# A change to a kernel

A Trainium2 kernel in raw Bass. Each change is traced through the code before it is run; then its result is given, and at the end why.

## The inputs

From the reference program:

~~~python
D_MODEL = 1024
BATCH = 1
SEQ = 256
DEPTH = 2
RWKV_HEADS = 8
RWKV_HEAD_DIM = 64
RWKV_WIDTH = RWKV_HEADS * RWKV_HEAD_DIM
DECAY_LORA = 64
AAA_LORA = 64
GATE_LORA = 128
RWKV_GN_EPS = 64e-5
RWKV_COLS = 3 * RWKV_WIDTH + DECAY_LORA + AAA_LORA + GATE_LORA
CONF_WIDTH = 256
CONF_CONV_WIDTH = 31
CONF_COLS = 2 * CONF_WIDTH
SHORT_WIDTH = 256
SHORT_CONV_WIDTH = 3
SHORT_COLS = 3 * SHORT_WIDTH
N_BRANCHES = 3
GATE_COLS = N_BRANCHES * D_MODEL
IN_COLS = RWKV_COLS + CONF_COLS + SHORT_COLS + GATE_COLS
D_FF = 2816
N_EXPERTS = 8
TOP_K = 2
EXPERT_FF = 2816
MOE_BLOCK = 256
LN_EPS = 1e-5
HEAD_DIM = 64
ROPE_THETA = 10000.0
EPS = 1e-6
NEG = -1e30
D_FF_2 = 4 * D_MODEL
N_MEM = 256
MEM_HEADS = 4
NSA_HEADS = 12
NSA_KV_HEADS = 3
NSA_GQA = NSA_HEADS // NSA_KV_HEADS
CMP_BLOCK = 32
CMP_STRIDE = 16
CMP_HIDDEN = 256
SEL_BLOCK = 64
SEL_TOPK = 16
WINDOW = 512
NSA_Q_BLOCK = 32
SEL_FORCE = 1e9
DIL_PATTERNS = ((128, 1), (512, 4), (2048, 16))
N_DIL_GROUPS = 3
DIL_SLOTS = 8
def setup_inputs(seed=0):
    out = dict(first_inputs(seed))
    for name, value in second_inputs(seed + 1).items():
        if name != "x":
            out[name + "_2"] = value
    return out
def setup_inputs(seed=0):
    import zlib
    import numpy as np
    out = dict(_drawn_inputs(seed))
    spreads = {}
    factors = {'rwkv_w2': 8.0,
     'rwkv_a0': 3.416,
     'rwkv_k_k': 8.0,
     'rwkv_k_a': 7.968,
     'rwkv_ln_g': 5.531,
     'rwkv_ln_b': 8.0,
     'conf_dw_b': 3.36,
     'conf_ln_g': 8.0,
     'conf_ln_b': 4.34,
     'attn_norm_2': 3.041,
     'mem_norm_2': 8.0,
     'mem_q_norm_2': 8.0,
     'mem_k_norm_2': 8.0,
     'a_q_norm_2': 6.576,
     'a_k_norm_2': 7.262,
     'a_cmp_b1_2': 8.0,
     'a_cmp_b2_2': 8.0,
     'kv_norm_2': 4.416,
     'kv_k_norm_2': 8.0,
     'b_q_norm_2': 8.0}
    for name, (base, spread) in spreads.items():
        noise = np.random.default_rng([zlib.crc32(name.encode()), seed]).standard_normal(out[name].shape)
        drawn = base * np.exp(spread * noise) if base else spread * noise
        out[name] = __import__('jax').numpy.asarray(drawn.astype(out[name].dtype))
    for name, factor in factors.items():
        out[name] = (out[name] * factor).astype(out[name].dtype)
    return out
~~~

## The kernel

This version passes the check below. Parts that the changes do not touch are left out, as marked.

~~~python
from contextlib import ExitStack
import concourse.bass as bass
from concourse import mybir
import numpy as np
F32 = mybir.dt.float32
F32R = mybir.dt.float32r
I32 = mybir.dt.int32
ALU = mybir.AluOpType
ACT = mybir.ActivationFunctionType
AX = mybir.AxisListType
P = 128
D = 1024
T = 256
TT = T // P
KB = D // P
# ... lines 16 to 22 left out
CHUNK = 64
# ... lines 24 to 28 left out
N_EXPERTS = 8
TOP_K = 2
D_FF = 2816
D_FF_2 = 4096
FCH = 256
CAP = 128
ITEMS = N_EXPERTS + (TOP_K * T) // (CAP + 1)
# ... lines 36 to 52 left out
PANEL = 2048
RING = 3
PC = PANEL // KB
PR = PANEL // D
class Fields:
    def __init__(self, *sizes):
        self.at, self.n = {}, 0
        for name, n in sizes:
            self.at[name] = (self.n, n)
            self.n += n
# ... lines 63 to 75 left out
CONST = Fields(("ident", P), ("ones", P), ("heads", P), ("tri", 2 * P), ("unit_mask", 4 * P), ("inv_mask", 3 * P),
# ... lines 77 to 80 left out
def shape_constants():
# ... lines 82 to 88 left out
    up, up_eq, low = same(CHUNK) & (i < j), same(CHUNK) & (i <= j), same(CHUNK) & (i > j)
# ... lines 90 to 116 left out
def chunk_panels(n, parts):
    order = []
    for step in range(n + 1):
        if step < n:
            order += [(p, step) for p in parts[:-1]]
        if step:
            order.append((parts[-1], step - 1))
    return order
# ... lines 125 to 127 left out
GROUP_FILL = (2, 1, 1, 1, 1, 1, 1, 0, 0)
CHUNK_FILL = (1, 1, 0)
def gates_done(tt, n, step, in_chunk):
    whole = 2 * sum(GROUP_FILL) + 2 * sum(CHUNK_FILL)
    done = tt * whole + (2 * sum(GROUP_FILL) + n * sum(CHUNK_FILL) + sum(CHUNK_FILL[:step + 1]) if in_chunk else
# ... lines 133 to 145 stand in the diff
            order += [("a_in", 0, n) for n in range(9)] + [("cmp", 0, n) for n in range(4)]
            order += [("a_out", 0, n) for n in range(4)]
        else:
            order += [("kv", 1, n) for n in range(4)] + [("b_in", 1, n) for n in range(7)]
            order += [("b_out", 1, n) for n in range(3)]
        order += [(p, l, n) for p, n in chunk_panels(D_FF_2 // FCH, ("mlp_up", "mlp_down"))]
    return order
ORDER = panel_order()
N_PANELS = len(ORDER)
FF_CHUNKS = D_FF // FCH
# ... lines 156 to 163 stand in the diff
    def next(self, name):
        self.count[name] = self.count.get(name, 0) + 1
        return self.count[name]
class PanelReader:
    def __init__(self, pe, ring, landed, used):
        self.pe, self.ring, self.landed, self.used = pe, ring, landed, used
        self.n, self.first, self.give_back = 0, 0, False
    def take(self, turn=0, per_turn=0):
        slot, fill = (self.first + self.n) % RING, self.n // RING + 1
        self.pe.wait_ge(self.landed[slot], (turn * (per_turn // RING) + fill) * 16)
        self.held = self.ring[:, self.step(), :]
        return self.held
    def step(self):
        slot = (self.first + self.n) % RING
        self.give_back = self.n > 0
        self.n += 1
        return slot
# ... lines 181 to 185 left out
        self.first, self.landed, self.used = (self.n + self.first) % RING, landed, used
        self.n, self.give_back = 0, False
    def mm(self, out, lhsT, rhs, start, stop):
        ins = self.pe.matmul(out, lhsT, rhs, start=start, stop=stop)
        if self.give_back:
            ins.then_inc(self.used, 1)
            self.give_back = False
        return ins
SIGNALS = """
panel_used_2 consts_in params_in ln_rows_in mem_in x_in out_stored panel_used cleared
dve_step act_step
x_turned xT_dve xT_act
proj_out proj_read shifted
lora_in lora_z lora_a lora_g decay_in aaa gate_lora
cum_mm decays kk_sq kk_mm kk_norm features bonus_in bonus_mm
turn_mm turned_dve turned_act unit_mm masks inv_mm inv_dve inv_act rhs_mm rhs u_mm u state_mm state o_mm o_read
# ... lines 202 to 208 stand in the diff
""".split()
def program(nc, weights, consts, attn_consts, cols, mids, rows, ln_rows, x, mem, out):
    ctx = ExitStack()
    with ctx:
        def sb(name, *shape, stack=ctx, dtype=F32):
            return stack.enter_context(nc.sbuf_tensor(name, [P, *shape], dtype))
# ... lines 215 to 221 stand in the diff
                plain = sb(name, *shape, stack=first)
            return plain, sb(name + "_lo", *shape, stack=stack, dtype=F32R)
        ring, ring_lo = twice_named("ring", RING, PANEL)
        x_tm = sb("x_tm", TT, D)
        xT, xT_lo = twice_named("xT", KB, T)
        cst = sb("cst", CONST.n)
# ... lines 228 to 232 left out
        ident = cst[:, CONST["ident"]]
# ... lines 234 to 277 left out
        sg_tok = kt
        yT = p_in
        mixT = sh[:, 0:KB, :]
        conv_sq = gb
        mixer.close()
# ... lines 283 to 288 stand in the diff
        ring_hi = sb("ring_hi", RING, PANEL, stack=split, dtype=F32R)
        xT_hi = sb("xT_hi", KB, T, stack=split, dtype=F32R)
        hT_hi = sb("hT_hi", 3, 2, T, stack=split, dtype=F32R)
        moe = ExitStack()
        E = N_EXPERTS
        rt = sb("rt", 6, E * E, stack=moe)
        moe_w = sb("moe_w", TT, E, stack=moe)
        moe_pos = sb("moe_pos", TT, E, stack=moe)
        tiles = sb("tiles", 4, E, stack=moe)
        in_item = sb("in_item", 4, (ITEMS + 1) * E, stack=moe)
        item_pos = sb("item_pos", TT, ITEMS + 1, stack=moe)
        item_w = sb("item_w", TT, ITEMS + 1, stack=moe)
        table = sb("table", ITEMS + 2, stack=moe)
        table_i = moe.enter_context(nc.sbuf_tensor("table_i", [P, ITEMS + 2], I32))
# ... lines 303 to 309 stand in the diff
        moe.close()
        split.close()
        attn = ExitStack()
        xn = sb("xn", TT, D, stack=attn)
        proj = sb("proj", TT, 11 * PC, stack=attn)
# ... lines 315 to 381 left out
            if kind == "mem":
                return mem_kv[:, l, k, (MEM_HEADS + h) * HEAD:(MEM_HEADS + h + 1) * HEAD]
            a = 512 + h * HEAD if kind == "dil" else {"sel": 1344, "win": 1728}[kind] + h // NSA_R * HEAD
            return proj[:, k, a:a + HEAD]
        def mlp_signals(kind):
# ... lines 387 to 400 stand in the diff
            sp.dma_start(x_tm[:], x.rearrange("(t p) d -> p t d", p=P)).then_inc(S["x_in"], 16)
            sp.dma_start(cst[:], consts).then_inc(S["consts_in"], 16)
            for i in range(RING):
                sp.dma_start(ring[:, i, :], weights[i]).then_inc(landed[i], 16)
            rounds = BEFORE_MOE // RING - 1
            with sp.Fori(0, rounds) as turn:
                for i in range(RING):
                    sp.wait_ge(S["panel_used"], turn * RING + (i + 1))
                    sp.dma_start(ring[:, i, :], weights[bass.ds(turn * RING + (RING + i), 1)].rearrange("a p n -> p (a n)")
                                 ).then_inc(landed[i], 16)
            for n in range((rounds + 1) * RING, BEFORE_MOE):
                sp.wait_ge(S["panel_used"], n - RING + 1)
                sp.dma_start(ring[:, n % RING, :], weights[n]).then_inc(landed[n % RING], 16)
            sp.wait_ge(S["items_ready"], 1)
            n_items = sp.value_load(table_i[0:1, 0:1], min_val=N_EXPERTS, max_val=ITEMS)
            with sp.Fori(0, n_items) as item:
# ... lines 417 to 424 stand in the diff
                slot = (BEFORE_MOE + i) % RING
                sp.wait_ge(S["panel_used"], n_items * PER_ITEM + (BEFORE_MOE + i - RING + 1))
                sp.dma_start(ring[:, slot, :], weights[AFTER_MOE + i]).then_inc(landed_2[slot], 16)
            rounds = (N_PANELS - AFTER_MOE) // RING - 1
            with sp.Fori(0, rounds) as turn:
                for i in range(RING):
                    slot = (BEFORE_MOE + i) % RING
                    sp.wait_ge(S["panel_used_2"], turn * RING + (i + 1))
                    sp.dma_start(ring[:, slot, :], weights[bass.ds(turn * RING + (AFTER_MOE + RING + i), 1)]
                                 .rearrange("a p n -> p (a n)")).then_inc(landed_2[slot], 16)
            for n in range((rounds + 1) * RING, N_PANELS - AFTER_MOE):
                slot = (BEFORE_MOE + n) % RING
                sp.wait_ge(S["panel_used_2"], n - RING + 1)
                sp.dma_start(ring[:, slot, :], weights[AFTER_MOE + n]).then_inc(landed_2[slot], 16)
            sp.wait_ge(S["y_read_2"], DEPTH)
            sp.dma_start(out.rearrange("(t p) d -> p t d", p=P), x_tm[:]).then_inc(S["out_stored"], 16)
            sp.wait_ge(S["out_stored"], 16)
        @block.tensor
        def _(pe):
            panels = PanelReader(pe, ring, landed, S["panel_used"])
            mm = panels.mm
# ... lines 446 to 467 left out
            def mixer_pe(l):
                quarters = [(j, q) for j in range(12, 24) for q in range(4)]
                def fill(n):
                    for _ in range(min(n, len(quarters))):
                        project(l, *quarters.pop(0))
# ... lines 473 to 523 left out
                for tt in range(TT):
                    tok = slice(tt * P, (tt + 1) * P)
                    for hg in range(2):
# ... lines 527 to 533 left out
                        for i in range(4):
                            c, lo = (4 * hg + i) // 2, HEAD * (i % 2)
# ... lines 536 to 550 left out
                        def part(t):
# ... lines 552 to 596 left out
                    for half in range(2):
# ... lines 598 to 618 left out
                        for h in range(RH):
                            c, lo = h // 2, HEAD * (h % 2)
# ... lines 621 to 628 left out
                        if q % 4 < 3:
                            for h in range(RH):
                                c, lo = h // 2, HEAD * (h % 2)
# ... lines 632 to 671 left out
            def rows_out(n_panels, lhs, done):
                for n in range(n_panels):
                    w = panels.take()
                    for i in range(PR):
                        kb = n * PR + i
# ... lines 677 to 681 left out
            def mm3(out, lhsT, rhs, start, stop):
                mm(out, lhsT[0], rhs[0], start=start, stop=False)
                pe.matmul(out, lhsT[0], rhs[1], start=False, stop=False)
                return pe.matmul(out, lhsT[1], rhs[0], start=False, stop=stop)
            def mlp_pe(kind, n_chunks, base, per_step, n_split, n_x):
# ... lines 687 to 689 left out
                def split_panel(turn, per_turn):
                    pe.wait_ge(S["split"], turn * per_turn + (n_split + panels.n - n0 + 1))
                    slot = panels.step()
                    return ring_hi[:, slot, :], ring_lo[:, slot, :]
                def first(i, slot, turn=0, per_turn=0, x_waits=False):
                    for g in range(2 if gated else 1):
                        w = split_panel(turn, per_turn)
                        b = bank[(2 * slot + g) if gated else slot]
                        for m in range(2):
                            for kb in range(KB):
                                if x_waits and g == 0 and m == 0 and kb % 2 == 0:
                                    pe.wait_ge(S["x_split"], 4 * n_x + kb // 2 + 1)
                                ins = mm3(b[:, m * T:(m + 1) * T], [t[:, kb * PC + m * P:][:, 0:P] for t in w], (xT_hi[:, kb, :], xT_lo[:, kb, :]),
                                          start=(kb == 0), stop=(kb == KB - 1))
                    ins.then_inc(sems["up"], 1)
                def last(i, slot, turn=0, per_turn=0, start=False, stop=False):
                    w = split_panel(turn, per_turn)
                    pe.wait_ge(sems["h"], i + 1)
                    for m in range(2):
                        for tt in range(TT):
                            h_ = [t[:, slot, m, tt * P:(tt + 1) * P] for t in (hT_hi, hT_lo)]
                            for h in range(2):
                                ins = mm3(bank[4 + 2 * tt + h][:], h_, [t[:, m * D + h * 512:][:, 0:512] for t in w],
                                          start=(start and m == 0), stop=(stop and m == 1))
                    ins.then_inc(sems["y"], 1)
                first(base, 0, x_waits=True)
# ... lines 716 to 720 left out
                turns = (n_chunks - lead) // per_step
                with pe.Fori(0, turns) as turn:
                    for s in range(lead, lead + per_step):
                        first(turn * per_step + (base + s), s % nb, turn, per_turn)
                        last(turn * per_step + (base + s - 1), (s - 1) % nb, turn, per_turn)
# ... lines 726 to 787 stand in the diff
                    if n >= 2:
                        pe.wait_ge(S["attn_read"], n - 1)
                    for tt in range(TT):
                        for kb in range(KB):
                            ins = mm(bank[4 + n % 2][:, tt * PC:(tt + 1) * PC], src[:, kb, tt * P:(tt + 1) * P],
                                     w[:, kb * PC:(kb + 1) * PC], start=(kb == 0), stop=(kb == KB - 1))
# ... lines 794 to 863 left out
            def attend(l):
# ... lines 865 to 900 left out
                def with_values(n):
# ... lines 902 to 907 left out
                    for i, (_, tt, k) in enumerate(parts):
                        at = 0 if tile is not None else tt * HEAD
                        first = i == 0 or parts[i - 1][1] != tt
                        last = i == len(parts) - 1 or parts[i + 1][1] != tt
# ... lines 912 to 990 left out
        def _(act):
            made = Made()
            def copy_xT(n, gain=None, bias=None):
                for i, b in enumerate((1, 3)):
                    act.wait_ge(S["x_turned"], 4 * n + b + 1)
                    for kk_ in range(2):
                        f = 2 * b + kk_
                        ins = act.activation(xT[:, f, :], bank[b][:, kk_ * T:(kk_ + 1) * T], ACT.Copy if bias is None else ACT.Identity,
                                             scale=1.0 if gain is None else c1(gain, f), bias=0.0 if bias is None else c1(bias, f))
# ... lines 1000 to 1031 left out
            def mixer_act(l):
                gate = list(range(12, 24))
# ... lines 1034 to 1081 left out
                for tt in range(TT):
# ... lines 1083 to 1091 left out
                    for half in range(2):
# ... lines 1093 to 1095 left out
                        lo = (2 * tt + half) * CHUNK
                        act.activation(oT[:, :, lo:lo + CHUNK], bank[5][:, 0:NC * CHUNK].rearrange("p (c t) -> p c t", c=NC),
                                       ACT.Copy).then_inc(S["o_read"], 1)
# ... lines 1099 to 1101 left out
                for n in range(2):
                    ins = act.activation(kk[:, 2 * n:2 * n + 2, :], bank[4 + n][:].rearrange("p (m t) -> p m t", m=2), ACT.Sqrt,
                                         scale=1.0 / HEAD, bias=eps("gn_eps"))
# ... lines 1105 to 1107 left out
                act.activation(conf_s[:, 0, :], bank[7][:, 0:T], ACT.Sqrt, scale=1.0 / CONF, bias=eps("ln_eps")).then_inc(S["conf_std"], 1)
# ... lines 1109 to 1119 left out
            def mlp_act(kind, n_chunks, base, per_step):
# ... lines 1121 to 1123 left out
                def chunk(i, slot, early):
                    act.wait_ge(sems["up"], i + 1)
# ... lines 1126 to 1128 left out
                    act.activation(gate_s[:, slot, :, :], b[:].rearrange("p (m t) -> p m t", m=2), func).then_inc(sems["out"], 1)
                lead = nb + (n_chunks - nb) % per_step
                for s in range(lead):
                    chunk(base + s, s % nb, s < nb)
                with act.Fori(0, (n_chunks - lead) // per_step) as turn:
                    for s in range(lead, lead + per_step):
                        chunk(turn * per_step + (base + s), s % nb, False)
# ... lines 1136 to 1158 stand in the diff
                elif n == 2:
                    act.wait_ge(S["y_read_2"], 1)
                else:
                    act.wait_ge(S["x_done"], 1 + n // 2)
                for tt in range(TT):
                    ins = act.activation(scr[:, tt, 0:D], src[:, tt, :], ACT.Square, accum_out=rs[:, tt:tt + 1])
                ins.then_inc(S["act_step"], 1)
                act.wait_ge(S["act_step"], made.next("act_step"))
                act.activation(rs[:, 2:2 + TT], rs[:, 0:TT], ACT.Sqrt, scale=1.0 / D, bias=eps("rms_eps")).then_inc(S["rms_std"], 1)
                act.wait_ge(S["rms_std"], made.next("rms_std"))
            def copy_tokens(l, dst, n_panels, n0):
                for j in range(n_panels):
                    n = n0 + j
                    act.wait_ge(S["attn_proj"], l * PANELS_ATTN[0] + n + 1)
                    act.activation(dst[:, :, j * PC:(j + 1) * PC], bank[4 + (l * PANELS_ATTN[0] + n) % 2][:].rearrange("p (t c) -> p t c", t=TT),
                                   ACT.Copy).then_inc(S["attn_read"], 1)
# ... lines 1175 to 1178 left out
            def head_std(l, i):
                at, size = set_stats(l, i)
                act.wait_ge(S["rms_ss"], l * N_SETS[0] + i + 1)
                act.activation(rs[:, at:at + size], rs[:, at:at + size], ACT.Sqrt, scale=1.0 / HEAD, bias=eps("rms_eps")).then_inc(S["qk_std"], 1)
# ... lines 1183 to 1277 left out
            for l in range(DEPTH):
# ... lines 1279 to 1283 left out
                else:
# ... lines 1285 to 1297 left out
                    for m in range(DEPTH):
                        for f in range(KB):
                            ins = act.activation(memT[m][:, f, :], bank[(2, 3, 6, 7)[f // 2]][:, f % 2 * T:][:, 0:T], ACT.Copy,
                                                 scale=c1(f"mem_norm{m}", f))
# ... lines 1302 to 1307 left out
        def _(dve):
# ... lines 1309 to 1533 left out
            def route():
# ... lines 1535 to 1573 left out
                count, items, start, end = (tiles[:, i, :] for i in range(4))
                copy(count, bank[1][:, TT * E:(TT + 1) * E]).then_inc(S["dve_step"], 1)
                dve.wait_ge(S["dve_step"], made.next("dve_step"))
                ts_(items, count, CAP + 0.5, 1.0, ALU.is_gt, ALU.add).then_inc(S["dve_step"], 1)
# ... lines 1578 to 1590 left out
                count = cst[:, CONST["count"]]
# ... lines 1592 to 1595 left out
                tt_(skip, number, start.unsqueeze(1).to_broadcast([P, n, E]), ALU.subtract).then_inc(S["dve_step"], 1)
# ... lines 1597 to 1599 left out
                tt_(work, its, count[:, 0:E].unsqueeze(1).to_broadcast([P, n, E]), ALU.mult).then_inc(S["dve_step"], 1)
# ... lines 1601 to 1603 left out
                copy(table_i[:], table[:]).then_inc(S["items_ready"], 1)
                dve.wait_ge(S["items_ready"], made.next("items_ready"))
# ... lines 1606 to 1608 left out
                    dve.wait_ge(S["dve_step"], made.next("dve_step"))
                    tt_(late, late, its, ALU.mult)
                    dve.tensor_reduce(item_w[:, tt, :], work, AX.X, ALU.add).then_inc(S["dve_step"], 1)
                    dve.wait_ge(S["dve_step"], made.next("dve_step"))
                    dve.tensor_reduce(item_pos[:, tt, :], late, AX.X, ALU.add).then_inc(S["dve_step"], 1)
                    dve.wait_ge(S["dve_step"], made.next("dve_step"))
# ... lines 1615 to 1647 stand in the diff
                                ts_(one_hot[:, tt, :], count, item_pos[:, tt, bass.ds(item + 1, 1)], None, ALU.is_equal)
# ... lines 1649 to 1665 stand in the diff
                    if b % 2:
                        dve.wait_ge(S["xT_act"], 2 * n + b // 2 + 1)
                    else:
                        dve.wait_ge(S["xT_dve"], 2 * n + b // 2 + 1)
                    copy(xT_hi[:, f, :], xT[:, f, :]).then_inc(S["dve_step"], 1)
                    dve.wait_ge(S["dve_step"], made.next("dve_step"))
                    tt_(xT_lo[:, f, :], xT[:, f, :], xT_hi[:, f, :].bitcast(F32), ALU.subtract).then_inc(S["x_split"], 1)
            def mlp_dve(kind, l, n_chunks, base, per_step, n_split):
# ... lines 1674 to 1678 left out
                def split_panel(turn=0, per_turn=0):
                    n = n0 + done[0]
                    slot = (first_slot + n) % RING
                    done[0] += 1
                    dve.wait_ge(arrived[slot], (turn * (per_turn // RING) + (n // RING + 1)) * 16)
                    copy(ring_hi[:, slot, :], ring[:, slot, :]).then_inc(S["split_hi"], 1)
                    dve.wait_ge(S["split_hi"], turn * per_turn + (n_split + done[0]))
                    tt_(ring_lo[:, slot, :], ring[:, slot, :], ring_hi[:, slot, :].bitcast(F32), ALU.subtract).then_inc(S["split"], 1)
                def hidden(i, slot, early):
# ... lines 1688 to 1691 left out
                    tt_(hT[:, slot, :, :], gate_s[:, slot, :, :], b[:].rearrange("p (m t) -> p m t", m=2), ALU.mult).then_inc(S["h_made"], 1)
                    dve.wait_ge(S["h_made"], i + h_before)
                    copy(hT_hi[:, slot, :, :], hT[:, slot, :, :]).then_inc(S["h_hi"], 1)
                    dve.wait_ge(S["h_hi"], i + h_before)
                    tt_(hT_lo[:, slot, :, :], hT[:, slot, :, :], hT_hi[:, slot, :, :].bitcast(F32), ALU.subtract).then_inc(sems["h"], 1)
                h_before = 1 if gated else FF_CHUNKS + 1
                per_turn = per_step * (ups + 1)
                def step(i, slot, early, turn=0):
                    split_panel(turn, per_turn)
                    hidden(i, slot, early)
                    for _ in range(ups):
                        split_panel(turn, per_turn)
# ... lines 1704 to 1746 left out
            def norm_heads(l, first, last):
                sets = head_sets(l)
                base = l * N_SETS[0]
                def squares(i):
                    src, n, panels_ = sets[i][0], sets[i][1], sets[i][5]
                    at, _ = set_stats(l, i)
# ... lines 1753 to 1760 left out
                def turn(i):
                    src, n, gain, rotary, place, _ = sets[i]
                    at, size = set_stats(l, i)
                    dve.wait_ge(S["qk_std"], base + i + 1)
                    dve.reciprocal(rs[:, at:at + size], rs[:, at:at + size]).then_inc(S["dve_step"], 1)
                    dve.wait_ge(S["dve_step"], made.next("dve_step"))
                    for tt in range(TT):
                        x3 = src[:, tt, :].rearrange("p (n e) -> p n e", e=HEAD)
                        tt_(x3, x3, rs[:, at + tt * n:at + (tt + 1) * n].unsqueeze(2).to_broadcast([P, n, HEAD]), ALU.mult).then_inc(S["dve_step"], 1)
                        dve.wait_ge(S["dve_step"], made.next("dve_step"))
                        tt_(x3, x3, row[:, gain:gain + HEAD].unsqueeze(1).to_broadcast([P, n, HEAD]), ALU.mult).then_inc(S["dve_step"], 1)
                        dve.wait_ge(S["dve_step"], made.next("dve_step"))
                        if rotary:
                            cos, sin = (atc[:, ATTN[f]].rearrange("p (t e) -> p t e", t=TT)[:, tt, :] for f in ("cos", "sin"))
                            if place is None:
                                d1, d2 = [x3[:, :, 0:32]], [x3[:, :, 32:]]
                            else:
                                d1, d2 = ([twice[:, tt, place:place + n, i, e:e + 32] for i in range(2)] for e in (0, 32))
                            rotate(d1, d2, x3, n, cos, sin).then_inc(S["dve_step"], 1)
                            dve.wait_ge(S["dve_step"], made.next("dve_step"))
# ... lines 1781 to 2021 left out
    moe = [f("moe_w_gate")[0], f("moe_w_up")[0], f("moe_w_down")[0]]
    a_in, a_out, kv, b_in, b_out = f("a_w_in_2")[0], f("a_w_out_2")[0], f("w_kv_shared_2"), f("b_w_in_2")[0], f("b_w_out_2")[0]
    cmp_w1, up, down = f("a_cmp_w1_2")[0], f("w_up_2"), f("w_down_2")
# ... lines 2025 to 2083 left out
~~~

## The check

Each version is built for the chip and then run in the instruction-level simulator with its race detector on. The run must end, and the outputs must be finite and agree with the reference within bounds. A version can fail by a data race, a semaphore race, a deadlock, NaN or inf, wrong values, a read of memory that it has not written, or a refusal by the build. The simulator fills memory that was never written with NaN and refuses most reads of bytes that still belong to an earlier tile.

## Change 1, to the kernel above

~~~diff
--- before.py
+++ after.py
@@ -133,13 +133,22 @@
                          n * sum(GROUP_FILL) + sum(GROUP_FILL[:step + 1]))
     return EARLY_GATES + done // 4
 MEM_PANELS = 2
+def expert_panels(n):
+    order = []
+    for step in range(n + 2):
+        if step < n:
+            order += [("gate", step), ("up", step)]
+        if step >= 2:
+            order.append(("down", step - 2))
+    return order
+EXPERT_ORDER = expert_panels(D_FF // FCH)
 def panel_order():
     order = []
     for l in range(DEPTH):
         order += [("w_in", l, n) for n in IN_ORDER] + [("mix", l, n) for n in range(4)]
         order += [("w_out", l, n) for n in range(4)]
         for e in range(N_EXPERTS if l else 1):
-            order += [(p, l, e * (D_FF // FCH) + n) for p, n in chunk_panels(D_FF // FCH, ("gate", "up", "down"))]
+            order += [(p, l, e * (D_FF // FCH) + n) for p, n in (EXPERT_ORDER if l else chunk_panels(D_FF // FCH, ("gate", "up", "down")))]
     order += [("mem_kv", l, n) for l in range(DEPTH) for n in range(MEM_PANELS)]
     for l in range(DEPTH):
         if l == 0:
@@ -156,8 +165,18 @@
 PER_ITEM = 3 * FF_CHUNKS
 BEFORE_FFN = ORDER.index(("gate", 0, 0))
 BEFORE_MOE = ORDER.index(("gate", 1, 0))
-MOE_SLOTS = [(BEFORE_MOE + i) % RING for i in range(RING)] + [RING + i for i in range(RING)]
 AFTER_MOE = BEFORE_MOE + N_EXPERTS * PER_ITEM
+class Places:
+    def __init__(self, slots, blocks):
+        assert sum(blocks) == PER_ITEM and max(blocks) == slots
+        self.slots, self.of = slots, [i for n in blocks for i in range(n)]
+    def back(self, k):
+        return min(next(d for d in range(1, 2 * PER_ITEM) if self.of[(k - d) % PER_ITEM] == self.of[k]), self.slots)
+    def fill(self, k):
+        return self.of[:k + 1].count(self.of[k]), self.of.count(self.of[k])
+MORE = RING + 1
+RAW = Places(RING + MORE, (7, 7, 7, 6, 6))
+HI = Places(RING + 1, (4, 4, 4, 4, 4, 4, 3, 3, 3))
 class Made:
     def __init__(self):
         self.count = {}
@@ -202,7 +221,8 @@
 gn_mean_mm gn_sq gn_var_mm gn_std branch_a conf_conv conf_mean_mm conf_sq conf_var_mm conf_std branch_b conf_silu branch_c
 mix_mm mixed wout_mm ln_x ln_std ln_z ln_x_done
 router_mm router_w router_exp gu_full act_out h_ready y_full y_read up_full relu_out h_ready_2 y_full_2 y_read_2
-counts_mm items_ready one_hot routed_mm xe_dve xe_act spread split_hi split x_split h_made h_hi e_split_hi e_split e_made e_hi mem_std mem_inv mem_x mem_turned mem_xT y_half y_sb scatter_mm acc_read
+counts_mm items_ready one_hot routed_mm xe_hi xe_lo spread split_hi split x_split h_made h_hi mem_std mem_inv mem_x mem_turned mem_xT
+e_wide e_split e_prod e_turned e_hT_hi y_half y_whole y_sb scatter_mm acc_read
 rms_ss rms_std rms_x attn_proj attn_read qk_std qk_ready turnq_mm turnq_dve turnq_act
 cmp_h_mm cmp_h cmp_o_mm cmp_tb cmp_kv cmp_k_std cmp_k_ready cmp_kT_mm cmp_kT cmp_s_mm cmp_s cmp_e cmp_p cmp_pT_mm cmp_pT cmp_pv_mm cmp_done
 score_mm score_max score_exp pT_mm pT pv_mm pv_read proj2_mm x_done nsa_gates
@@ -215,7 +235,7 @@
         S = {name: ctx.enter_context(nc.semaphore(name)) for name in SIGNALS}
         landed = [ctx.enter_context(nc.semaphore(f"panel_landed{i}")) for i in range(RING)]
         landed_2 = [ctx.enter_context(nc.semaphore(f"panel_landed_2_{i}")) for i in range(RING)]
-        landed_more = [ctx.enter_context(nc.semaphore(f"panel_landed_more_{i}")) for i in range(RING)]
+        landed_more = [ctx.enter_context(nc.semaphore(f"panel_landed_more_{i}")) for i in range(MORE)]
         bank = [ctx.enter_context(nc.psum_tensor(f"bank{i}", [P, 512], F32)) for i in range(8)]
         def twice_named(name, *shape, stack=ctx):
             with ExitStack() as first:
@@ -283,6 +303,9 @@
         mlp = ExitStack()
         gate_s = sb("gate_s", 3, 2, T, stack=mlp)
         hT, hT_lo = twice_named("hT", 3, 2, T, stack=mlp)
+        before_atc = ExitStack()
+        xe_lo = sb("xe_lo", KB, CAP, stack=before_atc, dtype=F32R)
+        before_atc.close()
         atc = sb("atc", ATTN.n, stack=mlp)
         mem_kv = sb("mem_kv", DEPTH, TT, 2 * MEM_HEADS * HEAD, stack=mlp)
         split = ExitStack()
@@ -303,7 +326,7 @@
         one_hot = sb("one_hot", TT, CAP, stack=moe)
         weighted = sb("weighted", TT, CAP, stack=moe)
         spread = sb("spread", TT, P, stack=moe)
-        xeT = sb("xeT", KB, CAP, stack=moe)
+        xe_hi = sb("xe_hi", KB, CAP, stack=moe, dtype=F32R)
         ring_more, ring_more_lo = twice_named("ring_more", RING, PANEL, stack=moe)
         y_sb = sb("y_sb", D, stack=moe)
         acc = sb("acc", TT, D, stack=moe)
@@ -387,14 +410,21 @@
             names = ("gu_full", "act_out", "h_ready", "y_full", "y_read") if kind == "ffn" else \
                 ("up_full", "relu_out", "h_ready_2", "y_full_2", "y_read_2")
             return dict(zip(("up", "out", "h", "y", "read"), (S[n] for n in names)))
+        h_tm = gate_s[:, 2]
         def moe_panel(k, item):
-            slot, fill = MOE_SLOTS[k % len(MOE_SLOTS)], k // len(MOE_SLOTS) + 1
-            per_item = len(range(k % len(MOE_SLOTS), PER_ITEM, len(MOE_SLOTS)))
-            if slot < RING:
+            i = RAW.of[k]
+            fill, per_item = RAW.fill(k)
+            if MORE - 1 <= i < MORE - 1 + RING:
+                slot = (BEFORE_MOE + i - (MORE - 1)) % RING
                 return ring[:, slot, :], ring_lo[:, slot, :], landed[slot], item * per_item + (len(range(slot, BEFORE_MOE, RING)) + fill)
-            return ring_more[:, slot - RING, :], ring_more_lo[:, slot - RING, :], landed_more[slot - RING], item * per_item + fill
+            if i < MORE - 1:
+                return ring_more[:, i, :], ring_more_lo[:, i, :], landed_more[i], item * per_item + fill
+            return xT[:].rearrange("p k t -> p (k t)"), xT_lo[:].rearrange("p k t -> p (k t)"), landed_more[MORE - 1], item * per_item + fill
+        def panel_hi(k):
+            i = HI.of[k]
+            return ring_hi[:, i, :] if i < RING else xT_hi[:].rearrange("p k t -> p (k t)")
         def moe_order(part, chunk):
-            return chunk_panels(FF_CHUNKS, (0, 1, 2)).index((part, chunk))
+            return EXPERT_ORDER.index((part, chunk))
         block = ctx.enter_context(nc.Block())
         @block.sync
         def _(sp):
@@ -417,8 +447,7 @@
                 expert = sp.value_load(table_i[0:1, bass.ds(item + 1, 1)], min_val=0, max_val=N_EXPERTS - 1)
                 for k in range(PER_ITEM):
                     place, _, sem, _ = moe_panel(k, item)
-                    back = len(MOE_SLOTS) if k >= len(MOE_SLOTS) else RING if k < RING else 3 * RING
-                    sp.wait_ge(S["panel_used"], item * PER_ITEM + (BEFORE_MOE + k - back + 1))
+                    sp.wait_ge(S["panel_used"], item * PER_ITEM + (BEFORE_MOE + k - RAW.back(k) + 1))
                     sp.dma_start(place, weights[bass.ds(expert * PER_ITEM + (BEFORE_MOE + k), 1)].rearrange("a p n -> p (a n)")
                                  ).then_inc(sem, 16)
             for i in range(RING):
@@ -726,62 +755,77 @@
                 panels.skip((turns - 1) * per_turn)
                 last(base + n_chunks - 1, (n_chunks - 1) % nb, stop=True)
             def moe_pe():
-                def first(s, item):
-                    for g in range(2):
-                        w, _, sem, n = moe_panel(moe_order(g, s), item)
-                        pe.wait_ge(sem, n * 16)
-                        panels.step()
-                        for m in range(2):
-                            o = bank[s % 2][:, (2 * g + m) * CAP:][:, 0:CAP]
-                            for kb in range(KB):
-                                ins = mm(o, w[:, kb * PC + m * P:][:, 0:P], xeT[:, kb, :], start=(kb == 0), stop=(kb == KB - 1))
-                    ins.then_inc(S["gu_full"], 1)
+                def weights_of(part, s, item):
+                    k = moe_order(part, s)
+                    pe.wait_ge(S["e_split"], item * PER_ITEM + (k + 1))
+                    panels.step()
+                    return panel_hi(k), moe_panel(k, item)[1]
+                def wide(part, s, item):
+                    w = weights_of(part, s, item)
+                    o = bank[s % 2][:, (0 if part == "gate" else FCH):][:, 0:FCH]
+                    for kb in range(KB):
+                        ins = mm3(o, (xe_hi[:, kb, :], xe_lo[:, kb, :]), [t[:, kb * PC:(kb + 1) * PC] for t in w], start=(kb == 0), stop=(kb == KB - 1))
+                    if part == "up":
+                        ins.then_inc(S["gu_full"], 1)
+                def turn(s, item):
+                    pe.wait_ge(S["e_prod"], item * FF_CHUNKS + (s + 1))
+                    for m in range(2):
+                        ins = pe.transpose(bank[6 + s % 2][:, m * CAP:(m + 1) * CAP], h_tm[:, s % 2, m * P:(m + 1) * P], ident)
+                    ins.then_inc(S["e_turned"], 1)
                 def last(s, item):
-                    w = (ring_hi[:, s % 2, :], moe_panel(moe_order(2, s), item)[1])
-                    pe.wait_ge(S["e_split"], item * FF_CHUNKS + (s + 1))
-                    panels.step()
+                    w = weights_of("down", s, item)
                     pe.wait_ge(S["h_ready"], item * FF_CHUNKS + (FF_CHUNKS + s + 1))
                     for h in range(2):
                         for m in range(2):
-                            ins = mm3(bank[2 + h][:], [t[:, s % 2, m, 0:CAP] for t in (hT_hi, hT_lo)], [t[:, m * D + h * 512:][:, 0:512] for t in w],
+                            ins = mm3(bank[2 + h][:], [t[:, s % 3, m, 0:CAP] for t in (hT_hi, hT_lo)], [t[:, m * D + h * 512:][:, 0:512] for t in w],
                                       start=(s == 0 and m == 0), stop=(s == FF_CHUNKS - 1 and m == 1))
-                        if s == FF_CHUNKS - 1 and h == 0:
-                            ins.then_inc(S["y_half"], 1)
-                    ins.then_inc(S["y_full"], 1)
+                        if s == FF_CHUNKS - 1:
+                            ins.then_inc(S["y_whole"] if h else S["y_half"], 1)
                 def gather():
                     for kb in range(KB):
                         for tt in range(TT):
                             ins = pe.matmul(bank[4 + kb // 4][:, kb % 4 * CAP:][:, 0:CAP], x_tm[:, tt, kb * P:(kb + 1) * P], one_hot[:, tt, :],
                                             start=(tt == 0), stop=(tt == TT - 1))
                     return ins
+                def scatter(n):
+                    pe.wait_ge(S["spread"], n + 1)
+                    for h in range(2):
+                        pe.wait_ge(S["y_sb"], 2 * n + (h + 1))
+                        for tt in range(TT):
+                            ins = pe.matmul(bank[4 + 2 * h + tt][:], spread[:, tt, :], y_sb[:, h * 512:(h + 1) * 512], start=True, stop=True)
+                        ins.then_inc(S["scatter_mm"], 1)
                 pe.wait_ge(S["items_ready"], 1)
                 n_items = pe.value_load(table_i[0:1, 0:1], min_val=N_EXPERTS, max_val=ITEMS)
                 pe.wait_ge(S["one_hot"], 1)
                 pe.wait_ge(S["ln_x_done"], 2 * DEPTH - 1)
                 gather().then_inc(S["routed_mm"], 1)
+                pe.wait_ge(S["spread"], 1)
+                pe.matmul(bank[2][:], spread[:, 0, :], x_tm[:, 0, 0:512], start=True, stop=True).then_inc(S["y_half"], 1)
+                pe.matmul(bank[3][:], spread[:, 0, :], x_tm[:, 0, 0:512], start=True, stop=True).then_inc(S["y_whole"], 1)
                 with pe.Fori(0, n_items) as item:
-                    pe.wait_ge(S["xe_dve"], item + 1)
-                    pe.wait_ge(S["xe_act"], item + 1)
-                    first(0, item)
+                    pe.wait_ge(S["xe_lo"], item + 1)
+                    wide("gate", 0, item)
+                    wide("up", 0, item)
+                    scatter(item)
                     for s in range(1, FF_CHUNKS):
-                        first(s, item)
-                        last(s - 1, item)
+                        wide("gate", s, item)
+                        if s == 1:
+                            pe.wait_ge(S["acc_read"], item + 2)
+                        turn(s - 1, item)
+                        wide("up", s, item)
+                        if s >= 2:
+                            last(s - 2, item)
+                    turn(FF_CHUNKS - 1, item)
                     pe.wait_ge(S["one_hot"], item + 2)
-                    pe.wait_ge(S["acc_read"], item + 1)
                     gather()
                     for tt in range(TT):
-                        ins = pe.transpose(bank[6][:, tt * P:(tt + 1) * P], weighted[:, tt, :], ident)
+                        ins = pe.transpose(bank[1][:, tt * P:(tt + 1) * P], weighted[:, tt, :], ident)
                     ins.then_inc(S["routed_mm"], 1)
+                    last(FF_CHUNKS - 2, item)
                     last(FF_CHUNKS - 1, item)
-                    pe.wait_ge(S["xe_dve"], item + 2)
-                    pe.wait_ge(S["xe_act"], item + 2)
-                    pe.wait_ge(S["spread"], item + 1)
-                    for h in range(2):
-                        pe.wait_ge(S["y_sb"], 2 * item + (h + 1))
-                        for tt in range(TT):
-                            ins = pe.matmul(bank[4 + 2 * h + tt][:], spread[:, tt, :], y_sb[:, h * 512:(h + 1) * 512], start=True, stop=True)
-                        ins.then_inc(S["scatter_mm"], 1)
-                pe.wait_ge(S["acc_read"], n_items + 1)
+                pe.wait_ge(S["xe_lo"], n_items + 1)
+                scatter(n_items)
+                pe.wait_ge(S["acc_read"], n_items + 2)
             def project_tokens(n_panels, n0, src=xT):
                 for n in range(n0, n0 + n_panels):
                     w = panels.take()
@@ -1136,23 +1180,50 @@
             def moe_act():
                 act.wait_ge(S["items_ready"], 1)
                 n_items = act.value_load(table_i[0:1, 0:1], min_val=N_EXPERTS, max_val=ITEMS)
-                def tokens():
-                    return act.activation(xeT[:, 4:8, :], bank[5][:].rearrange("p (k c) -> p k c", k=4), ACT.Copy)
-                act.wait_ge(S["routed_mm"], 1)
-                tokens().then_inc(S["xe_act"], 1)
+                def widen(part, s, item):
+                    k = moe_order(part, s)
+                    w, _, sem, n = moe_panel(k, item)
+                    act.wait_ge(sem, n * 16)
+                    act.wait_ge(S["panel_used"], item * PER_ITEM + (BEFORE_MOE + k - HI.back(k) + 1))
+                    act.activation(panel_hi(k), w, ACT.Copy).then_inc(S["e_wide"], 1)
+                def silu(s, item):
+                    act.wait_ge(S["gu_full"], item * FF_CHUNKS + (FF_CHUNKS + s + 1))
+                    act.activation(gate_s[:, s % 2, 0, :], bank[s % 2][:, 0:FCH], ACT.Silu).then_inc(S["act_out"], 1)
+                def hidden_hi(s, item):
+                    act.wait_ge(S["e_turned"], item * FF_CHUNKS + (s + 1))
+                    act.activation(hT_hi[:, s % 3, :, 0:CAP], bank[6 + s % 2][:, 0:2 * CAP].rearrange("p (m c) -> p m c", m=2), ACT.Copy
+                                   ).then_inc(S["e_hT_hi"], 1)
+                def tokens_hi(n):
+                    act.wait_ge(S["routed_mm"], n + 1)
+                    for h in range(2):
+                        ins = act.activation(xe_hi[:, 4 * h:4 * h + 4, :], bank[4 + h][:].rearrange("p (k c) -> p k c", k=4), ACT.Copy)
+                    ins.then_inc(S["xe_hi"], 1)
+                def y_out(n):
+                    act.wait_ge(S["y_half"], n + 1)
+                    act.activation(y_sb[:, 0:512], bank[2][:], ACT.Copy).then_inc(S["y_sb"], 1)
+                    act.wait_ge(S["y_whole"], n + 1)
+                    act.activation(y_sb[:, 512:], bank[3][:], ACT.Copy).then_inc(S["y_sb"], 1)
+                act.activation(spread[:], cst[:, 0:TT * P].rearrange("p (t k) -> p t k", t=TT), ACT.Copy, scale=0.0).then_inc(S["spread"], 1)
+                tokens_hi(0)
                 with act.Fori(0, n_items) as item:
+                    widen("gate", 0, item)
+                    widen("up", 0, item)
+                    y_out(item)
                     for s in range(FF_CHUNKS):
-                        act.wait_ge(S["gu_full"], item * FF_CHUNKS + (FF_CHUNKS + s + 1))
-                        act.wait_ge(S["h_ready"], item * FF_CHUNKS + (FF_CHUNKS + max(s - 1, 0)))
-                        act.activation(gate_s[:, s % 2, :, 0:CAP], bank[s % 2][:, 0:2 * CAP].rearrange("p (m c) -> p m c", m=2), ACT.Silu
-                                       ).then_inc(S["act_out"], 1)
-                    act.wait_ge(S["routed_mm"], item + 2)
-                    tokens().then_inc(S["xe_act"], 1)
-                    act.activation(spread[:], bank[6][:, 0:T].rearrange("p (t k) -> p t k", t=TT), ACT.Copy).then_inc(S["spread"], 1)
-                    act.wait_ge(S["y_half"], item + 1)
-                    act.activation(y_sb[:, 0:512], bank[2][:], ACT.Copy).then_inc(S["y_sb"], 1)
-                    act.wait_ge(S["y_full"], item * FF_CHUNKS + 2 * FF_CHUNKS)
-                    act.activation(y_sb[:, 512:], bank[3][:], ACT.Copy).then_inc(S["y_sb"], 1)
+                        if s + 1 < FF_CHUNKS:
+                            widen("gate", s + 1, item)
+                        if s:
+                            hidden_hi(s - 1, item)
+                        if s + 1 < FF_CHUNKS:
+                            widen("up", s + 1, item)
+                        silu(s, item)
+                        if s:
+                            widen("down", s - 1, item)
+                    hidden_hi(FF_CHUNKS - 1, item)
+                    widen("down", FF_CHUNKS - 1, item)
+                    tokens_hi(item + 1)
+                    act.activation(spread[:], bank[1][:, 0:T].rearrange("p (t k) -> p t k", t=TT), ACT.Copy).then_inc(S["spread"], 1)
+                y_out(n_items)
             def rms(n, src):
                 if n == 0:
                     act.wait_ge(S["ln_x_done"], 2 * DEPTH)
@@ -1615,33 +1686,54 @@
             def moe_dve():
                 count = cst[:, CONST["count"]]
                 n_items = dve.value_load(table_i[0:1, 0:1], min_val=N_EXPERTS, max_val=ITEMS)
-                def tokens():
-                    return copy(xeT[:, 0:4, :], bank[4][:].rearrange("p (k c) -> p k c", k=4))
-                def split_down(s, item):
-                    w, lo, sem, n = moe_panel(moe_order(2, s), item)
-                    dve.wait_ge(sem, n * 16)
-                    copy(ring_hi[:, s % 2, :], w).then_inc(S["e_split_hi"], 1)
-                    dve.wait_ge(S["e_split_hi"], item * FF_CHUNKS + (s + 1))
-                    tt_(lo, w, ring_hi[:, s % 2, :].bitcast(F32), ALU.subtract).then_inc(S["e_split"], 1)
+                def split_panel(part, s, item):
+                    k = moe_order(part, s)
+                    w, lo, _, _ = moe_panel(k, item)
+                    dve.wait_ge(S["e_wide"], item * PER_ITEM + (k + 1))
+                    tt_(lo, w, panel_hi(k).bitcast(F32), ALU.subtract).then_inc(S["e_split"], 1)
+                def product(s, item):
+                    dve.wait_ge(S["act_out"], item * FF_CHUNKS + (FF_CHUNKS + s + 1))
+                    tt_(h_tm[:, s % 2, :], gate_s[:, s % 2, 0, :], bank[s % 2][:, FCH:2 * FCH], ALU.mult).then_inc(S["e_prod"], 1)
+                def hidden_lo(s, item):
+                    dve.wait_ge(S["e_hT_hi"], item * FF_CHUNKS + (s + 1))
+                    tt_(hT_lo[:, s % 3, :, 0:CAP], bank[6 + s % 2][:, 0:2 * CAP].rearrange("p (m c) -> p m c", m=2),
+                        hT_hi[:, s % 3, :, 0:CAP].bitcast(F32), ALU.subtract).then_inc(S["h_ready"], 1)
+                def tokens_lo(n):
+                    dve.wait_ge(S["xe_hi"], n + 1)
+                    for h in range(2):
+                        ins = tt_(xe_lo[:, 4 * h:4 * h + 4, :], bank[4 + h][:].rearrange("p (k c) -> p k c", k=4),
+                                  xe_hi[:, 4 * h:4 * h + 4, :].bitcast(F32), ALU.subtract)
+                    ins.then_inc(S["xe_lo"], 1)
+                def accumulate(n):
+                    for h in range(2):
+                        dve.wait_ge(S["scatter_mm"], 2 * n + (h + 1))
+                        for tt in range(TT):
+                            a = acc[:, tt, h * 512:(h + 1) * 512]
+                            ins = tt_(a, a, bank[4 + 2 * h + tt][:], ALU.add)
+                    ins.then_inc(S["acc_read"], 1)
+                    dve.wait_ge(S["acc_read"], n + 2)
                 for tt in range(TT):
                     ins = ts_(one_hot[:, tt, :], count, item_pos[:, tt, 0:1], None, ALU.is_equal)
                 ins.then_inc(S["one_hot"], 1)
-                dve.wait_ge(S["routed_mm"], 1)
-                tokens().then_inc(S["xe_dve"], 1)
+                tokens_lo(0)
                 ts_(acc[:], x_tm[:], ALPHA, None, ALU.mult).then_inc(S["acc_read"], 1)
+                dve.wait_ge(S["acc_read"], 1)
                 with dve.Fori(0, n_items) as item:
+                    split_panel("gate", 0, item)
+                    split_panel("up", 0, item)
                     for s in range(FF_CHUNKS):
+                        if s + 1 < FF_CHUNKS:
+                            split_panel("gate", s + 1, item)
                         if s:
-                            split_down(s - 1, item)
-                        dve.wait_ge(S["act_out"], item * FF_CHUNKS + (FF_CHUNKS + s + 1))
-                        dve.wait_ge(S["y_full"], item * FF_CHUNKS + (FF_CHUNKS + max(s - 1, 0)))
-                        h, hi = hT[:, s % 2, :, 0:CAP], hT_hi[:, s % 2, :, 0:CAP]
-                        tt_(h, gate_s[:, s % 2, :, 0:CAP], bank[s % 2][:, 2 * CAP:].rearrange("p (m c) -> p m c", m=2), ALU.mult
-                            ).then_inc(S["e_made"], 1)
-                        dve.wait_ge(S["e_made"], item * FF_CHUNKS + (s + 1))
-                        copy(hi, h).then_inc(S["e_hi"], 1)
-                        dve.wait_ge(S["e_hi"], item * FF_CHUNKS + (s + 1))
-                        tt_(hT_lo[:, s % 2, :, 0:CAP], h, hi.bitcast(F32), ALU.subtract).then_inc(S["h_ready"], 1)
+                            hidden_lo(s - 1, item)
+                            if s + 1 < FF_CHUNKS:
+                                split_panel("up", s + 1, item)
+                            product(s, item)
+                            split_panel("down", s - 1, item)
+                        else:
+                            product(s, item)
+                            split_panel("up", s + 1, item)
+                            accumulate(item)
                         if s == 2:
                             dve.wait_ge(S["routed_mm"], item + 1)
                             for tt in range(TT):
@@ -1649,17 +1741,10 @@
                                 ins = ts_(weighted[:, tt, :], count, item_pos[:, tt, bass.ds(item, 1)], item_w[:, tt, bass.ds(item, 1)],
                                           ALU.is_equal, ALU.mult)
                             ins.then_inc(S["one_hot"], 1)
-                    split_down(FF_CHUNKS - 1, item)
-                    dve.wait_ge(S["routed_mm"], item + 2)
-                    tokens().then_inc(S["xe_dve"], 1)
-                    dve.wait_ge(S["acc_read"], item + 1)
-                    for h in range(2):
-                        dve.wait_ge(S["scatter_mm"], 2 * item + (h + 1))
-                        for tt in range(TT):
-                            a = acc[:, tt, h * 512:(h + 1) * 512]
-                            ins = tt_(a, a, bank[4 + 2 * h + tt][:], ALU.add)
-                    ins.then_inc(S["acc_read"], 1)
-                dve.wait_ge(S["acc_read"], n_items + 1)
+                    hidden_lo(FF_CHUNKS - 1, item)
+                    split_panel("down", FF_CHUNKS - 1, item)
+                    tokens_lo(item + 1)
+                accumulate(n_items)
             def split_x(n):
                 for b in range(4):
                     f = slice(2 * b, 2 * b + 2)
~~~

### Trace

1. Hunks in order.
 - Panel order: `expert_panels`, `EXPERT_ORDER`; layer 1 of `ORDER` becomes g0 u0 g1 u1 g2 u2 d0 g3 u3 d1 ...
 - `Places` tables: `RAW` has 7 raw slots, `HI` has 4 hi slots, `MORE`=4.
 - Signals: five go, seven come; one more `landed_more`.
 - `xe_lo` is allocated under `atc`; `xeT` becomes `xe_hi` (F32R).
 - `moe_panel`, `panel_hi`, `h_tm`; xT/xT_lo and xT_hi become panel slots.
 - SP: wait distance from `RAW.back`.
 - PE: three-pass `wide`, transpose `turn`, `last`, a deferred `scatter`, dummy matmuls into banks 2 and 3.
 - ACT: `widen`, `silu`, `hidden_hi`, `tokens_hi`, `y_out`. DVE: `split_panel`, `product`, `hidden_lo`, `tokens_lo`, `accumulate`.

2. Tables. FF_CHUNKS=11, PER_ITEM=33. RAW blocks 7+7+7+6+6=33, max 7; HI 6*4+3*3=33, max 4; both asserts hold. In EXPERT_ORDER, for middle s, g(s)=3s-2, u(s)=3s-1, d(s)=3s+6; the end is g10=28, u10=29, d8=30, d9=31, d10=32. An xT slot holds 8*256=2048=PANEL columns, so shapes agree.

3. Does a raw DMA overwrite a live slot? k=7 goes to slot 0, back 7: panel 0 used. k=27, previous 21, back 6. k=0 of a next item: previous 27, back 6. k=6: previous 20, d=19, capped at 7, which waits for more. Item 0, k=3: the ring slot of BEFORE_MOE waits `panel_used` >= BEFORE_MOE-2, so panel BEFORE_MOE-3, its former tenant, is used. After the loop, refill i waits through the last item's k=30+i, exactly the last tenant of RAW slot 3+i. The raw ring closes.

4. Is xT free when k=6 lands there? SP passes `sp.wait_ge(S["items_ready"], 1)` first, and routing comes from the router product over xT. Printed MoE code gathers from x_tm, not xT. Fill counts: slots 0 to 5 take five per item, slot 6 three; `RAW.fill` returns those, and landed starts at its old base.

5. Hi slots and `widen`. k=4 (slot 0) waits panel 0 used, given by the first mm of panel 1. Tail: k=27 waits panel 24, given by g9's first mm. k=30 waits panel 27, given by g10's first mm. Next item's k=2 waits panel 32, given by g0's first mm. `mm3` starts with `mm`, so every step gives its increment, 33 per item.

6. Can three in-order queues lock? First trip: ACT widens g0, u0, does y_out(0), then g1, u1, silu0. PE does g0, u0, scatter(0), g1, then waits `acc_read` item+2. DVE splits g0, u0, g1, does product0, splits u1, then accumulate(0). y_out(0) needs `y_half` 1 from the dummy, ahead of the loop; scatter needs `spread` 1 from ACT's zero activation. All are met.
 Middle, s=8: ACT g9, hidden_hi 7, u9, silu8, d7. d7 waits PE's g9, whose split came from the already widened g9. s=9: ACT's g10 waits u9's first mm; PE reaches it after turn(8), which needs product(8), already possible after silu8. u10 waits last(7), which needs d7 split and hidden_lo 7, both in DVE's s=8 trip.
 Last: hidden_hi 10 follows turn(10) after last(8); d10 waits last(8)'s first mm. No cycle appears.

7. PSUM. Bank s%2: PE's g(s) comes after turn(s-2), which waited `e_prod`; product follows silu. Gate has finished before up's start flag clears the bank's bits, so the Trainium skill's zero-region rule (PSUM page) costs nothing here. Banks 6/7: turn(s) follows last(s-2), which waited `h_ready`; turn(0) follows the `acc_read` wait. Banks 4/5: gather is later than that wait; scatter follows `xe_lo` item+1, itself after `xe_hi`. Bank 1 for the weighted transposes: turn(10) has waited every product. ACT's read of it precedes `spread` item+2, and PE's next g1 is after scatter's spread wait. Banks 2/3: last(0) comes after scatter's `y_sb` waits. No two engines meet in a bank.

8. SBUF hazards. h_tm[s%2]: product(s) needs silu(s), after u(s), after turn(s-2). hT slot s%3: hidden_hi(s) needs turn(s) in loop s+1, after last(s-3). y_sb: y_out(n+1) needs y_half n+2, later on PE than scatter(n). one_hot and weighted: s==2 waits `routed_mm` item+1, fired by the final transpose. spread is rewritten after routed_mm item+2.

9. Counts. acc_read: 1 initially, +1 per accumulate, n_items+1 of them; PE waits n_items+2. scatter_mm 2n+1, 2n+2. y_sb the same. y_half and y_whole n+1. h_ready, gu_full and act_out keep the FFN base of 11. A removed y_full increment leaves no printed MoE waiter.

10. Values. Accumulate(0) adds 0 times x_tm through zeros: spread is scale 0.0 over ident and ones, finite. Each later scatter uses the spread made at the end of its own item: weighted at item i reads `bass.ds(item, 1)` at s==2, after the one-ahead start where column 0 was gathered, so y_out(i+1) pairs with item i. `wide` gives [token, f], `turn` restores [f, token] per m, matching `last`.

11. Legality. ACT Copy into F32R and subtraction into F32R lo: DVE already wrote hi and lo in this form; ACT reading SBUF or PSUM and writing 4-byte elements to SBUF is allowed by the PSUM and ScalarE pages of the Trainium skill, which does not say how ACT rounds F32R. Lo is computed from the stored hi, so the sum stays right. The lo tile lies over its raw tile, so the subtraction is in place, element for element. The zeroed spread and every xe tile are written before being read. No SBUF growth except xe_lo, 4096 bytes under `atc`.

12. Does anything fill atc while xe_lo lives? `before_atc.close()` lets atc take those bytes. The load of atc is in lines left out, so that cannot be closed; the name shows the overlay is meant, and printed uses of ATTN are in attention only.

13. Weighing: queues, banks, slots and counts all close on printed lines. The riskiest new access is the DMA of raw panels into xT, closed by SP's `items_ready` wait together with `RAW.back`; the residual doubt is the unseen atc load, which would appear as a data race. The forecast is a pass.

Verdict before the run: it passes the check (chance of passing: 79 in 100).

### Result

The version passed the check.

## Why change 1 passed

A near version failed with a data race:

~~~text
PsumBankConflict: PSUM bank conflict (core 0): PE WRITE(bank6) and the earlier Activation READ(bank6) both use PSUM bank 6, partitions 0-31, and nothing orders them: the earlier instruction is Activation instruction #279 and engine PE is only synchronized with Activation instructions through #277.
Prior Instruction I-8188 : ACT Activation wait:S[e_turned]>=R[Activation_tmp_8185] out=[dt.float32r@hT_hi_set+512:[[1536, 128], [256, 2], [1, 128]]] in=[dt.float32@bank6_set:[[512, 128], [1, 256]], 0, 1, 0] func=ActivationFunctionType.Copy  update:S[e_hT_hi]++1
[cut]
~~~

From that version to this one:

~~~diff
--- before.py
+++ after.py
@@ -820,8 +820,9 @@
                     gather()
                     for tt in range(TT):
-                        ins = pe.transpose(bank[6][:, T + tt * P:][:, 0:P], weighted[:, tt, :], ident)
+                        ins = pe.transpose(bank[1][:, tt * P:(tt + 1) * P], weighted[:, tt, :], ident)
                     ins.then_inc(S["routed_mm"], 1)
                     last(FF_CHUNKS - 2, item)
                     last(FF_CHUNKS - 1, item)
+                pe.wait_ge(S["xe_lo"], n_items + 1)
                 scatter(n_items)
                 pe.wait_ge(S["acc_read"], n_items + 2)
@@ -1222,5 +1223,5 @@
                     widen("down", FF_CHUNKS - 1, item)
                     tokens_hi(item + 1)
-                    act.activation(spread[:], bank[6][:, T:2 * T].rearrange("p (t k) -> p t k", t=TT), ACT.Copy).then_inc(S["spread"], 1)
+                    act.activation(spread[:], bank[1][:, 0:T].rearrange("p (t k) -> p t k", t=TT), ACT.Copy).then_inc(S["spread"], 1)
                 y_out(n_items)
             def rms(n, src):
~~~

The place that broke is the PSUM home of the `weighted` transposes. PE issues them after `turn(FF_CHUNKS - 1, item)` and `gather()`, while ACT's `hidden_hi(10)` may still be reading bank 6 (10 % 2 = 0). No PE wait on that read comes before `last(FF_CHUNKS - 1, item)`.

The passing version writes `bank[1][:, tt * P:(tt + 1) * P]`. Bank 1's last readers are silu(9) and product(9). `turn(10)` waits on `e_prod`, which follows both, before the transposes issue. ACT's later read of bank 1 ends before the next g1, because `scatter` waits on `spread`.

The near version wrote `bank[6][:, T + tt * P:]`. The message names the ACT read: it waits on `e_turned`, writes `hT_hi_set+512` (slot 1) and reads bank 6. Slot 1 with an even s leaves 4 or 10. s = 4 is ordered through `last(4)`, so it is 10. The PE write is not named, but between `turn(10)` and the wait in `last(10)` only the transposes write bank 6. Disjoint columns do not help: by message and PSUM page, the rule is bank × quadrant.

The added `pe.wait_ge(S["xe_lo"], n_items + 1)` keeps the final `scatter` off banks 4 and 5 until `tokens_lo` has read them; its absence alone was not run.

The trace in hindsight. The forecast was right. Step 7 decided it: "turn(10) has waited every product" is what frees bank 1, and its `spread` clause covers the next item. It also has scatter follow `xe_lo`, which for the last call rests on the added wait. Step 8 is loose for item 0 alone, where `routed_mm` 1 is fired by the first `gather()` and not by a transpose. The tables of steps 2, 3 and 5 recount correctly, among them back 6 at k=27, cap 7 at k=6, and panel 24 = d6. Step 13 ranked the DMA into xT as riskiest, while the near run broke on bank 6. Step 12 rested on left-out lines about the `atc` load. The pass shows no race there under the simulator, and settles the in-place F32R split there too; nothing about the chip.

To carry over. When a PSUM result is given spare columns of a bank that another engine still reads, check for a wait before the write that covers that engine's last read of the whole bank; disjoint columns in the same quadrants are not enough.
